# A change to a kernel

A Trainium2 kernel in Tile for eight cores. Each change is traced through the code before it is run; then its result is given, and at the end why.

## The inputs

From the reference program:

~~~python
D_MODEL = 2048
BATCH = 1
SEQ = 128
DEPTH = 2
DEC_BATCH = 1
DEC_SEQ = 512
PAST_LEN = 128
GRID_W = 64
N_DIR = 2
EPS = 1e-6
ROPE_BASE = 10000.0
GLA_HEADS = 6
GLA_DK = 64
GLA_DV = 128
GLA_WIDTH = GLA_HEADS * GLA_DV
GLA_QK_WIDTH = GLA_HEADS * GLA_DK
GLA_LORA = 16
GLA_CHUNK = 64
GLA_GATE_NORM = 16.0
GLA_LOG_DECAY_MIN = -1.0
CM_GROUPS = 4
CM_GROUP_DIM = 128
CM_WIDTH = CM_GROUPS * CM_GROUP_DIM
CM_CHUNK = 128
RW_HEADS = 12
RW_HEAD_DIM = 64
RW_WIDTH = RW_HEADS * RW_HEAD_DIM
RW_DECAY_LORA = 64
RW_ICLR_LORA = 64
RW_GN_EPS = 64e-5
MIX_WIDTH = GLA_WIDTH + CM_WIDTH + RW_WIDTH
SPLIT_SIZES = (GLA_QK_WIDTH, GLA_QK_WIDTH, GLA_WIDTH, GLA_WIDTH, GLA_LORA,
               CM_WIDTH, CM_WIDTH, CM_WIDTH,
               RW_WIDTH, RW_WIDTH, RW_WIDTH, RW_WIDTH, RW_DECAY_LORA, RW_ICLR_LORA)
IN_WIDTH = 7056
kernel_name = 'hybrid_gla_chunkmlp_rwkv7_dit_step'
_first_inputs = setup_float32
_narrow_inputs = setup_float32
~~~

The reference program's inputs, by name, type and shape, before any split over the cores:

~~~text
x_prompt: bfloat16 [1, 128, 2048]
x_sample: bfloat16 [1, 512, 2048]
state_gla: bfloat16 [1, 2, 2, 6, 64, 128]
state_rwkv: bfloat16 [1, 2, 2, 12, 64, 64]
c: bfloat16 [1, 2048]
c_ctx: bfloat16 [2048]
w_mod: bfloat16 [2, 2048, 6144]
b_mod: bfloat16 [2, 6144]
norm_w: bfloat16 [2, 2048]
w_in: bfloat16 [2, 2048, 7056]
w_out: bfloat16 [2, 2048, 2048]
gla_a2: bfloat16 [2, 2, 16, 384]
gla_a_bias: bfloat16 [2, 2, 384]
gla_norm_w: bfloat16 [2, 768]
cm_norm_w: bfloat16 [2, 512]
cm_ws: bfloat16 [2, 4, 128, 128]
cm_bs: bfloat16 [2, 4, 128]
rw_w0: bfloat16 [2, 2, 768]
rw_w2: bfloat16 [2, 2, 64, 768]
rw_a0: bfloat16 [2, 2, 768]
rw_a2: bfloat16 [2, 2, 64, 768]
rw_kk: bfloat16 [2, 768]
rw_ka: bfloat16 [2, 768]
rw_rk: bfloat16 [2, 12, 64]
rw_gn_w: bfloat16 [2, 768]
final_norm_w: bfloat16 [2048]
~~~

## The kernel

This version passes the check below. Parts that the changes do not touch are left out, as marked.

~~~python
import numpy as np
import ml_dtypes
from contextlib import ExitStack
from concourse import mybir
import concourse.bass as bass
ACT = mybir.ActivationFunctionType
ALU = mybir.AluOpType
BF = mybir.dt.bfloat16
F32 = mybir.dt.float32
I32 = mybir.dt.int32
NCORE = 8
T = 640
NT = 5
NCH = 10
HPO = 1200
C0 = float(np.exp(-0.5))
SEGS = ((0, 0, 128), (1, 128, 640))
def input_shard_spec():
    return {}
def _consts():
    p = np.arange(128)
    q = p % 64
    b = p // 64
    same = b[:, None] == b[None, :]
    c = {}
    c["ident"] = np.eye(128)
    c["tri"] = np.concatenate([
        same * (p[:, None] <= p[None, :]), same * (p[:, None] < p[None, :]),
        same * (p[:, None] >= p[None, :]), same * (p[:, None] > p[None, :])], axis=1)
    i = np.arange(64)
    ms = []
    for d in range(2):
        if d == 0:
            st = i[None, :] > q[:, None]
            inc = i[None, :] >= q[:, None]
            sa = i[None, :] < q[:, None]
        else:
            st = i[None, :] < q[:, None]
            inc = i[None, :] <= q[:, None]
            sa = i[None, :] > q[:, None]
        ms += [st, inc, st, inc, sa]
    c["mask"] = np.concatenate(ms, axis=1)
    c["id2"] = (q[:, None] == i[None, :])
# ... lines 44 to 65 left out
    c["cos"] = np.concatenate([cos, cos], axis=0)
    c["sin"] = np.concatenate([sin, sin], axis=0)
    c = {k: c[k] for k in ("ident", "ones", "ones2", "tri", "bo", "cent", "id2", "mask", "eq", "rq", "ek", "rk_", "cos", "sin")}
    off, o = {}, 0
    for k, v in c.items():
        off[k] = (o, v.shape[1])
        o += v.shape[1]
    arr = np.concatenate([v.astype(np.float32) for v in c.values()], axis=1)
    return arr.astype(ml_dtypes.bfloat16), off
def kernel(tc, ins, outs):
    with ExitStack() as es:
        _build(es, tc, ins, outs)
def _build(es, tc, ins, outs):
    nc = tc.nc
    es.enter_context(nc.allow_low_precision(reason="bf16 data"))
    GR = [list(range(NCORE))]
    cst = es.enter_context(tc.sbuf_pool(name="cst", bufs=1))
    wp = es.enter_context(tc.sbuf_pool(name="wp", bufs=1))
    wp2 = es.enter_context(tc.sbuf_pool(name="wp2", bufs=2))
    wm_p = es.enter_context(tc.sbuf_pool(name="wm", bufs=2))
    big = es.enter_context(tc.sbuf_pool(name="bigs", bufs=1))
    st = es.enter_context(tc.sbuf_pool(name="st", bufs=1))
    roR = es.enter_context(tc.sbuf_pool(name="roR", bufs=13))
    roG = es.enter_context(tc.sbuf_pool(name="roG", bufs=12))
    rf = es.enter_context(tc.sbuf_pool(name="rf", bufs=1))
    tp = es.enter_context(tc.sbuf_pool(name="tp", bufs=2))
    t1p = es.enter_context(tc.sbuf_pool(name="t1p", bufs=1))
    pb = es.enter_context(tc.psum_pool(name="pb", bufs=1))
    psm = es.enter_context(tc.psum_pool(name="psm", bufs=4))
    pid = nc.partition_id()
    def tab(vals):
        e = vals[0]
        slope = vals[1] - vals[0]
        if slope:
            e = e + slope * pid
        for j in range(1, 8):
            d = vals[j] - vals[j - 1] - slope
            if d:
                e = e + d * ((pid + (8 - j)) >> 3)
        return nc.s_assert_within(e, min(vals), max(vals), skip_runtime_bounds_check_because="a table over the 8 core indices") if not isinstance(e, int) else e
    def PB(w="R"):
        return pb.tile([128, 1024], F32, name="pb" + w)
    def PS(dt=F32):
        return psm.tile([128, 512 if dt == F32 else 1024], dt, name="pst")
    def V(t, lo, n):
        return t[:, lo:lo + n]
    mm = nc.tensor.matmul
    arr, off = _consts()
    cdram = nc.inline_tensor(arr)
    CW = arr.shape[1]
    C = cst.tile([128, CW], BF, name="C")
    CE = off["tri"][0]
    nc.sync.dma_start(out=C[:, 0:CE], in_=cdram[:, 0:CE])
    def cc_(k, lo=0, n=None):
        o, w = off[k]
        return C[:, o + lo:o + (w if n is None else lo + n)]
    ident = cc_("ident")
    mk = np.zeros((8, 128, 4), np.float32)
    for c in range(8):
        mk[c, :64, 0] = 1.0
        mk[c, 64:, 0] = 1.0 if c >= 4 else 0.0
        mk[c, 64:, 1] = 0.0 if c >= 4 else 1.0
        mk[c, :, 2] = 1.0 if c < 6 else 0.0
        mk[c, :, 3] = 0.0 if c < 6 else 1.0
    mkd = nc.inline_tensor(mk)
    MK = cst.tile([128, 4], F32, name="MK")
    nc.sync.dma_start(out=MK[:], in_=mkd[bass.ds(pid, 1), :, :].rearrange("a p c -> (a p) c"))
    R = list(range(8))
    own64 = [64 * c for c in R]
    sec64 = [256 + 64 * c for c in R]
    glaH = [min(c, 5) for c in R]
    cmG = [128 * max(c - 6, 0) for c in R]
    cmR = [64 * (c ^ 4) for c in R]
    prm = cst.tile([128, 128], BF, name="prm")
    nc.vector.memset(prm[:], 0.0)
    ROW = {}
    rr = [0]
    def addrow(name, n, at=None):
        if at is not None:
            rr[0] = at
        ROW[name] = rr[0]
        rr[0] += n
        return ROW[name]
    def load_wmod(l, parts, r_=None):
        v = ins["w_mod"][l].rearrange("(kt p) n -> p kt n", p=128)
        r_ = {} if r_ is None else r_
        for s in parts:
            t = wm_p.tile([128, 16, 256], BF, name="wmod")
            nc.sync.dma_start(out=t[:], in_=v[:, :, bass.ds(256 * pid + 2048 * s, 256)])
            r_[s] = t
        return r_
    def two(v):
        return v.rearrange("r (a n) -> r a n", n=64)
    def pair_rows(v, r0, n):
        w = v.rearrange("r (g n) -> r g n", n=64)
        nc.scalar.dma_start(out=prm[r0:r0 + n, :].rearrange("r (a n) -> r a n", a=2), in_=w[:, bass.ds(pid, 2, step=4), :])
# ... lines 162 to 172 left out
    xin = st.tile([128, 2, T], BF, name="rh")[:].rearrange("p a b -> p (a b)").rearrange("p (t n) -> p t n", t=NT)
# ... lines 174 to 177 left out
    def late_params():
        r0 = addrow("rw_a0", 4, 64)
        pair_rows(ins["rw_a0"].rearrange("l d n -> (l d) n"), r0, 4)
        for nm in ("rw_kk", "rw_ka", "rw_gn_w"):
            r0 = addrow(nm, 2)
            pair_rows(ins[nm], r0, 2)
        r0 = addrow("rw_rk", 2)
        pair_rows(ins["rw_rk"].rearrange("l h n -> l (h n)"), r0, 2)
# ... lines 186 to 195 left out
    PR = cst.tile([128, 128], F32, name="PR")
    def prm_t(lo, hi_):
        pp_ = PS(BF)
        nc.tensor.transpose(pp_[:, 0:64], prm[lo:hi_, :], ident[lo:hi_, lo:hi_])
        nc.vector.tensor_copy(PR[:, lo:hi_], pp_[:, 0:64])
    prm_t(0, 64)
    def col(name, i=0):
        r = ROW[name] + i
        return PR[:, r:r + 1]
    t4 = [0, 0, 0, 0, 1, 1, 1, 1]
    oG = [0 if c < 6 else c - 5 for c in R]
    def offs(a, second):
        return tab([a + 64 * c for c in R]), tab(second)
    WSPEC = {
# ... lines 210 to 224 left out
    WORD = ["WA", "LO", "K", "R", "V", "QK", "GV", "RG", "GG"]
    def load_win(l, names, d=None, gate=None):
        v = ins["w_in"][l].rearrange("(kt p) n -> p kt n", p=128)
        d = {} if d is None else d
        for nm in names:
            t = wp.tile([128, 16, 16 if nm == "LO" else 128], BF, name="w" + nm)
            if gate is not None:
                gate(t)
                gate = None
            for lo, n, f in WSPEC[nm]:
                o = f()
                src = v[:, :, o:o + n] if isinstance(o, int) else v[:, :, bass.ds(o, n)]
                nc.sync.dma_start(out=t[:, :, lo:lo + n], in_=src)
            d[nm] = t
        return d
    def load_wout(l, gate=None):
        t = wp.tile([128, 8, 2, 256], BF, name="wout")
        v = ins["w_out"][l]
        if gate is not None:
            gate(t)
        cs = bass.ds(256 * pid, 256)
        nc.sync.dma_start(out=t[:, 0:6, 1, :], in_=v[0:768, cs].rearrange("(s p) n -> p s n", p=128))
        nc.sync.dma_start(out=t[:, 6:8, 1, :], in_=v[768:1024, cs].rearrange("(s p) n -> p s n", p=128))
        nc.sync.dma_start(out=t[0:64, :, 0, :], in_=v[1280:1792, cs].rearrange("(s p) n -> p s n", p=64))
        nc.sync.dma_start(out=t[64:128, 0:4, 0, :], in_=v[1024:1280, cs].rearrange("(s p) n -> p s n", p=64))
        nc.sync.dma_start(out=t[64:128, 4:8, 0, :], in_=v[1792:2048, cs].rearrange("(s p) n -> p s n", p=64))
        return t
    def load_small(l, eng):
        d = {}
        W2 = wp2.tile([128, 2, 128], BF, name="W2")
        A2 = wp2.tile([128, 2, 128], BF, name="A2")
# ... lines 256 to 263 left out
        GA2 = wp2.tile([128, 2, 64], BF, name="GA2")
        o = bass.ds(tab([64 * h for h in glaH]), 64)
        eng.dma_start(out=GA2[0:16], in_=ins["gla_a2"][l].rearrange("d r n -> r d n")[:, :, o])
        eng.dma_start(out=GA2[16:17], in_=ins["gla_a_bias"][l:l + 1][:, :, o])
        BSG = wp2.tile([128, 128], BF, name="BSG")
        gG = bass.ds(tab([max(c - 6, 0) for c in R]), 1)
        gR = bass.ds(tab([(c ^ 4) >> 1 for c in R]), 1)
        eng.dma_start(out=BSG[:], in_=ins["cm_bs"][l, gG, :].to_broadcast([128, 128]))
        BSR = wp2.tile([128, 128], BF, name="BSR")
        eng.dma_start(out=BSR[:], in_=ins["cm_bs"][l, gR, :].to_broadcast([128, 128]))
        WS = t1p.tile([128, 2, 128], BF, name="WS")
        eng.dma_start(out=WS[:, 0, :], in_=ins["cm_ws"][l, gG, :, :].rearrange("a i j -> (a i) j"))
        eng.dma_start(out=WS[:, 1, :], in_=ins["cm_ws"][l, gR, :, :].rearrange("a i j -> (a i) j"))
        SI = t1p.tile([128, 2, 128], BF, name="SI")
        nc.gpsimd.memset(SI[:], 0.0)
        for lo, b0 in ((0, [c for c in R]), (64, [4 + c for c in R])):
            eng.dma_start(out=SI[lo:lo + 64, :, lo:lo + 64],
                                in_=ins["state_rwkv"][0, l, :, bass.ds(tab(b0), 1), :, :].rearrange("d a v k -> v (d a) k"))
        SGI = wp2.tile([128, 128], BF, name="SGI")
        for d_ in range(2):
            eng.dma_start(out=SGI[64 * d_:64 * d_ + 64, :],
                                in_=ins["state_gla"][0, l, d_, bass.ds(tab(glaH), 1), :, :].rearrange("a k v -> (a k) v"))
        d.update(W2=W2, A2=A2, GA2=GA2, BSG=BSG, BSR=BSR, SGI=SGI, WS=WS, SI=SI)
        return d
    def derive(l, d):
        WS, SI, BSG, BSR = d["WS"], d["SI"], d["BSG"], d["BSR"]
        p = PS(BF)
        WST = wp2.tile([128, 2, 128], BF, name="WST")
        for i in range(2):
            nc.tensor.transpose(p[:, i * 128:(i + 1) * 128], WS[:, i, :], ident)
        nc.any.tensor_copy(WST[:].rearrange("p a n -> p (a n)"), p[:, 0:256])
        p = PS(BF)
        for i in range(2):
            nc.tensor.transpose(p[:, i * 128:(i + 1) * 128], SI[:, i, :], ident)
        SIT = wp2.tile([128, 2, 128], BF, name="SIT")
        nc.any.tensor_copy(SIT[:].rearrange("p a n -> p (a n)"), p[:, 0:256])
        PC = wp2.tile([128, 16], F32, name="PC")
        ka = col("rw_ka", l)
        nc.vector.tensor_scalar(PC[:, 0:1], ka, 0.5, None, ALU.mult)
        nc.vector.tensor_scalar(PC[:, 1:2], ka, -0.5, 1.0, ALU.mult, ALU.add)
        for d_ in range(2):
            nc.vector.tensor_scalar(PC[:, 2 + d_:3 + d_], col("rw_a0", 2 * l + d_), 0.5, None, ALU.mult)
        nc.vector.tensor_tensor(PC[:, 4:5], col("rw_gn_w", l), MK[:, 0:1], ALU.mult)
        nc.vector.tensor_tensor(PC[:, 5:6], col("cmR", l), MK[:, 1:2], ALU.mult)
        nc.vector.tensor_tensor(PC[:, 6:7], col("gla_norm", l), MK[:, 2:3], ALU.mult)
        nc.vector.tensor_tensor(PC[:, 7:8], col("cmG", l), MK[:, 3:4], ALU.mult)
        RKB = wp2.tile([128, 128], BF, name="RKB")
        nc.vector.tensor_tensor(PC[:, 8:9], col("rw_rk", l), MK[:, 0:1], ALU.mult)
        nc.vector.tensor_scalar(RKB[:], cc_("bo"), PC[:, 8:9], None, ALU.mult)
        nc.vector.tensor_scalar(BSG[:], BSG[:], MK[:, 3:4], None, ALU.mult)
        nc.vector.tensor_scalar(BSR[:], BSR[:], MK[:, 1:2], None, ALU.mult)
        d.update(WST=WST, SIT=SIT, PC=PC, RKB=RKB)
    xT = cst.tile([128, 2, T], F32, name="xT")
    for j in range(2):
        p = PS(BF)
        for t in range(NT):
            nc.tensor.transpose(p[:, t * 128:(t + 1) * 128], xin[:, t, j * 128:(j + 1) * 128], ident)
        nc.vector.tensor_copy(xT[:, j, :], p[:, 0:T])
    cr = ROW["cond"]
    sc_t = cst.tile([128, 32], F32, name="sc_t")
    nc.scalar.activation(sc_t[:], PR[:, cr:cr + 32], ACT.Tanh, scale=0.5)
    nc.vector.tensor_scalar(sc_t[:], sc_t[:], 0.5, 0.5, ALU.mult, ALU.add)
    SC = cst.tile([128, 2, 16], BF, name="SC")
    nc.vector.tensor_tensor(SC[:].rearrange("p a k -> p (a k)"), sc_t[:], PR[:, cr:cr + 32], ALU.mult)
    MOD = [cst.tile([128, 6, 2], F32, name=f"mod{l}") for l in range(2)]
    def modulation(l, wmod, parts):
        M = MOD[l]
        for s in parts:
            p = PS()
            for j in range(2):
                for kt in range(16):
# ... lines 335 to 344 left out
    def rsqrt_small(ps, n, scale, eps, op=ALU.add):
        xs = tp.tile([128, 10], F32, name="rs_x")
        y = tp.tile([128, 10], F32, name="rs_y")
        nc.vector.tensor_scalar(xs[:, 0:n], ps, scale, eps, ALU.mult, op)
        nc.gpsimd.tensor_tensor(y[:, 0:n], xs[:, 0:n], NHALF[:, 0:n], ALU.pow)
        return y
    def rsqrt_act(ps, n, scale, eps_ap):
        xs = tp.tile([128, 10], F32, name="rq_x")
        y = tp.tile([128, 10], F32, name="rq_y")
        nc.scalar.activation(xs[:, 0:n], ps, ACT.Sqrt, scale=scale, bias=eps_ap)
        nc.vector.reciprocal(y[:, 0:n], xs[:, 0:n])
        return y
    def stats(pieces, nh, rhs_n):
        p = PS()
        for t in range(NT):
            for i, (sq, rhs) in enumerate(pieces):
                mm(p[:, t * nh:(t + 1) * nh], lhsT=sq[:, t * 128:(t + 1) * 128], rhs=rhs,
                   start=i == 0, stop=i == len(pieces) - 1)
        return p[:, 0:NT * nh]
    def bcast(y, nh, which="R"):
        rep = tp.tile([128, NT, 128], BF, name="rep")
        w = 128 // nh
        nc.vector.tensor_copy(rep[:].rearrange("p t (h w) -> p (t h) w", w=w),
                              y[:, 0:NT * nh].unsqueeze(2).to_broadcast([128, NT * nh, w]))
        p = PB(which)
        for t in range(NT):
            mm(p[:, t * 128:(t + 1) * 128], lhsT=rep[:, t, :], rhs=ident, start=True, stop=True)
        return p[:, 0:T]
    def gather(dst, src, pat, tag):
        with tc.collective(replica_groups=GR, shared_outs=[dst], sems=1) as cc:
            (recv,) = cc.sems
            inc = cc.remote_dma_broadcast_einops(dst, src, remote_sem=recv, repeat=pat)
            cc.wait_inc(recv, inc, acquire=[dst])
    def rms(tag):
        sq = [sb("xsq0"), sb("xsq1")]
        for j in range(2):
            nc.scalar.activation(sq[j], xT[:, j, :], ACT.Square)
        p = stats([(sq[0], cc_("ones", 0, 1)), (sq[1], cc_("ones", 0, 1))], 1, 1)
        mine = tp.tile([128, NT], F32, name="ssm")
        every = tp.tile([128, 8, NT], F32, name="sse")
        nc.vector.tensor_copy(mine[:], p)
        gather(every[:], mine[:], "R p j -> S p R j", tag)
        tot = tp.tile([128, NT], F32, name="sst")
# ... lines 388 to 390 left out
    MT = cst.tile([128, 2, NCH, 128], BF, name="MT")
    nc.gpsimd.memset(MT[:], 0.0)
    ZB = cst.tile([128, 128], BF, name="ZB")
    nc.gpsimd.memset(ZB[:], 0.0)
    SH = cst.tile([128, 2, 80], BF, name="SH")
# ... lines 396 to 398 left out
    EPS = cst.tile([128, 2], F32, name="EPS")
    nc.gpsimd.memset(EPS[:, 0:1], 1e-6)
    nc.gpsimd.memset(EPS[:, 1:2], 64e-5)
    NHALF = cst.tile([128, 10], F32, name="NHALF")
    nc.gpsimd.memset(NHALF[:], -0.5)
    lnq = cst.tile([128, 1], F32, name="lnq")
    nc.gpsimd.memset(lnq[:], float(np.log(0.125)))
    def make_h(l, M, gate1=None, gate2=None):
        hT = big.tile([128, 8, 2, T], BF, name="xch")
# ... lines 408 to 410 left out
        h = st.tile([128, 2, T], BF, name="OM")
        for j in range(2):
            tmp = sb("htmp", dt=F32)
            nc.vector.tensor_tensor(tmp[:], xT[:, j, :], bc, ALU.mult)
            for cd, a, b in SEGS:
# ... lines 416 to 425 left out
    KTO = list(range(0, 16, 2)) + list(range(1, 16, 2))
    def gproj(hT, w, n, which):
        p = PB(which)
        for i, kt in enumerate(KTO):
            for a, b in ((0, 512), (512, T)):
                mm(p[0:n, a:b], lhsT=w[:, kt, 0:n], rhs=hT[:, kt // 2, kt % 2, a:b], start=i == 0, stop=i == 15)
            if i % 4 == 3:
                yield
        return p[0:n, 0:T]
    def shp(t, shape):
        if len(shape) == 2:
            return t[:]
        if len(shape) == 3:
            return t[:].rearrange("p (a b) -> p a b", a=shape[1])
        return t[:].rearrange("p (a b c) -> p a b c", a=shape[1], b=shape[2])
    def sb(name, shape=(128, T), dt=BF):
        if dt == F32:
            return shp(rf.tile([128, T], F32, name="rf"), shape)
        return shp(roR.tile([128, T], BF, name="roR"), shape)
    def sg(name, shape=(128, T)):
        return shp(roG.tile([128, T], BF, name="roG"), shape)
    def sk(name, shape=(128, T), dt=BF):
        return st.tile(list(shape), dt, name=name)
    def acp(out, in_):
        nc.scalar.activation(out, in_, ACT.Copy)
    def vcp(out, in_):
        nc.vector.tensor_copy(out, in_)
    ps_ = [slice(0, 64), slice(64, 128)]
    tri = [cc_("tri", 256 * d, 256) for d in range(2)]
    def silu_gate(p, tg, g, o):
        nc.scalar.activation(tg, p, ACT.Tanh, scale=0.5)
        nc.scalar.activation(g, p, ACT.Copy, scale=0.5)
        nc.vector.scalar_tensor_tensor(o, tg, 1.0, g, ALU.add, ALU.mult)
    def cm(vT, sqs, wst, bs, nw, rows, vcols, vt, out, u):
        p = PS(BF)
        for t in range(NT):
            nc.tensor.transpose(p[:, t * 128:(t + 1) * 128], vT[:, t * 128:(t + 1) * 128], ident)
        y = rsqrt_small(stats(sqs, 1, 1), NT, 1.0 / 128.0, 1e-6)
        nc.vector.tensor_tensor(vt, p[:, 0:T].rearrange("p (t n) -> p t n", n=128),
                                y[:, 0:NT].unsqueeze(2).to_broadcast([128, NT, 128]), ALU.mult)
        yield
        p = PB("G")
        for t in range(NT):
            mm(p[rows, t * 128:(t + 1) * 128], lhsT=vt[:, t, vcols], rhs=wst, start=True, stop=True)
        nc.vector.scalar_tensor_tensor(out[rows, :].rearrange("p (t n) -> p t n", n=128),
                                       p[rows, 0:T].rearrange("p (t n) -> p t n", n=128), nw[rows, :],
                                       bs[rows, :].unsqueeze(1).to_broadcast([bs[rows, :].shape[0], NT, 128]),
                                       ALU.mult, ALU.add)
        nc.vector.tensor_tensor(out[rows, :], out[rows, :], u[rows, :], ALU.mult)
        yield
    hi = slice(64, 128)
    def layer(l, hT, W, S, M, wout, wm, wm_next, S_next):
        PC = S["PC"]
        OMT = sk("OM", (128, 2, T))
        OM = [OMT[:, 0, :], OMT[:, 1, :]]
        SM = sk("SM", (128, 256))
        k, r, v, kkn, bon, rg = sk("k"), sk("r"), sk("v"), sk("kkn"), sk("bon"), sk("rg")
        ALS = sk("ALS", (128, 2, T))
        box = {}
        def run(g):
            while True:
                try:
                    next(g)
                except StopIteration as e:
                    return e.value
        def glgen():
# ... lines 492 to 494 left out
            acp(qk[:], p)
            p = PB("G")
            for t in range(NT):
                mm(p[:, t * 128:(t + 1) * 128], lhsT=ALS[0:17, 1, t * 128:(t + 1) * 128],
                   rhs=S["GA2"][0:17].rearrange("p d n -> p (d n)"), start=True, stop=True)
            yield
            ez = sg("ez")
# ... lines 502 to 510 left out
            VG = sg("VG", (128, NT, 128))
            p = PB("G")
            for t in range(NT):
                for d in range(2):
                    mm(p[ps_[d], t * 128:(t + 1) * 128], lhsT=la[:, t, d * 64:(d + 1) * 64], rhs=tri[d][:, 0:128],
                       start=True, stop=True)
            yield
            eb, enb = sg("eb"), sg("enb")
# ... lines 519 to 523 left out
            nc.scalar.activation(enb[:], p[:, 0:T], ACT.Exp, scale=-1.0)
            p = PS(BF)
            for t in range(NT):
                nc.tensor.transpose(p[:, t * 128:(t + 1) * 128], gv[:, t * 128:(t + 1) * 128], ident)
# ... lines 528 to 530 left out
            for e_, r_, ex in (("eq", "rq", eb), ("ek", "rk_", enb)):
                t1, t2 = sg("rt1"), sg("rt2")
                p = PB("G")
                for a, b in ((0, 512), (512, T)):
                    mm(p[:, a:b], lhsT=cc_(e_), rhs=qk[:, a:b], start=True, stop=True)
                nc.vector.tensor_tensor(t1[:], p[:, 0:T], cc_("cos"), ALU.mult)
                yield
                p = PB("G")
                for a, b in ((0, 512), (512, T)):
                    mm(p[:, a:b], lhsT=cc_(r_), rhs=qk[:, a:b], start=True, stop=True)
                nc.vector.tensor_tensor(t2[:], p[:, 0:T], cc_("sin"), ALU.mult)
                nc.gpsimd.tensor_tensor(t1[:], t1[:], t2[:], ALU.add)
# ... lines 543 to 561 left out
            for d in range(2):
                p = PS()
                for t in range(NT):
                    for q in range(2):
                        cs = slice(t * 128 + q * 64, t * 128 + q * 64 + 64)
                        mm(p[ps_[q], t * 64:(t + 1) * 64], lhsT=kg[ps_[d], cs], rhs=qt[ps_[d], cs], start=True, stop=True)
                nc.vector.tensor_tensor(AGm[:, d], p[:, 0:320].rearrange("p (t n) -> p t n", n=64),
                                        cc_("mask", 320 * d + 64, 64).unsqueeze(1).to_broadcast([128, NT, 64]), ALU.mult)
                yield
            KTT = sg("KTT", (128, NT, 128))
            p = PS(BF)
            for t in range(NT):
                nc.tensor.transpose(p[:, t * 128:(t + 1) * 128], kg[:, t * 128:(t + 1) * 128], ident)
            acp(KTT.rearrange("p t n -> p (t n)"), p[:, 0:T])
            yield
            NG = sk("NG", (128, NCH, 128))
            for q in range(2):
                for t in range(NT):
                    c = 2 * t + q
                    p = PS()
                    mm(p[:, 0:128], lhsT=KTT[ps_[q], t, :], rhs=VG[ps_[q], t, :], start=True, stop=True)
                    nc.scalar.activation(NG[:, c, :], p[:, 0:128], ACT.Copy, scale=eg[:, c:c + 1])
                    if t % 2:
                        yield
            SG = sk("SG", (128, NCH, 128))
# ... lines 587 to 606 left out
            for q in range(2):
                p = PS()
                for t in range(NT):
                    c = 2 * t + q
                    cs = slice(c * 64, c * 64 + 64)
                    po = p[:, t * 64:(t + 1) * 64]
                    mm(po, lhsT=SG[:, c, :], rhs=qt[:, cs], start=True, stop=False)
                    for d in range(2):
                        mm(po, lhsT=VG[ps_[q], t, :], rhs=AGm[ps_[q], d, t, :], start=False, stop=d == 1)
                pv = p[:, 0:320].rearrange("p (t n) -> p t n", n=64)
                vcp(og.rearrange("p (t q n) -> p t q n", q=2, n=64)[:, :, q, :], pv)
                nc.scalar.activation(osq.rearrange("p (t q n) -> p t q n", q=2, n=64)[:, :, q, :], pv, ACT.Square)
                yield
            y = rsqrt_small(stats([(osq, cc_("ones", 0, 1))], 1, 1), NT, 1.0 / 128.0, 1e-6)
            on = sg("on")
            nc.vector.scalar_tensor_tensor(on[:], og[:], PC[:, 6:7], bcast(y, 1, "G"), ALU.mult, ALU.mult)
            yield
            sqv = sg("cms")
            nc.gpsimd.tensor_tensor(sqv[:], qk[:], qk[:], ALU.mult)
            yield
            cmg = sg("cmo")
            yield from cm(qk, [(sqv, cc_("ones", 0, 1))], S["WST"][:, 0, :], S["BSG"], PC[:, 7:8], slice(0, 128),
                          slice(0, 128), sg("cmvt", (128, NT, 128)), cmg, gv)
            nc.vector.tensor_tensor(on[:], on[:], cmg[:], ALU.add)
            nc.vector.tensor_tensor(OM[1], on[:], gg[:], ALU.mult)
            OT = big.tile([128, 8, 2, T], BF, name="xch")
            box["OT"] = OT
            gather(OT[:, :, 1, :], OM[1], "R p f -> S p R f", f"og{l}")
            yield
            sq1, sq2 = sg("cms1"), sg("cms2")
            nc.vector.tensor_tensor(sq1[hi, :], k[hi, :], k[hi, :], ALU.mult)
            nc.vector.tensor_tensor(sq2[hi, :], v[hi, :], v[hi, :], ALU.mult)
            yield
            cmo = sg("cmo2")
            yield from cm(k, [(sq1[hi, :], cc_("ones", 0, 1)[hi, :]), (sq2[hi, :], cc_("ones", 0, 1)[hi, :])],
                          S["WST"][:, 1, :], S["BSR"], PC[:, 5:6], hi, hi, sg("cmvt", (128, NT, 128)), cmo, r)
            box["cmo"] = cmo
            yield
            if wm_next is not None:
                modulation(l + 1, wm_next, (1,))
                yield
                derive(l + 1, S_next)
        gen = glgen()
        hp = ExitStack()
        hp.enter_context(tc.high_priority(HPO))
        def fill(n=1):
            with tc.high_priority(-HPO):
                for _ in range(n):
                    try:
                        next(gen)
                    except StopIteration:
                        return False
            return True
        hs8 = sk("rh", (128, 2, T))[:].rearrange("p a f -> p (a f)").rearrange("p (r a f) -> p r a f", r=8, a=2)
        for j in range(2):
            vcp(hs8[:, :, j, :], hT[:, :, j, bass.ds(80 * pid, 80)])
        pw = PS()
        for i, kt in enumerate(KTO):
            mm(pw[:, 0:80], lhsT=W["WA"][:, kt, :], rhs=hs8[:, kt // 2, kt % 2, :], start=i == 0, stop=i == 15)
        for i, kt in enumerate(KTO):
            mm(pw[0:16, 128:208], lhsT=W["LO"][:, kt, :], rhs=hs8[:, kt // 2, kt % 2, :], start=i == 0, stop=i == 15)
        nc.scalar.activation(SH[0:64, 0, :], pw[0:64, 0:80], ACT.Tanh)
        vcp(SH[64:128, 1, :], pw[64:128, 0:80])
        vcp(SH[0:16, 1, :], pw[0:16, 128:208])
        gather(ALS[:].rearrange("p a (r f) -> p a r f", r=8), SH[:], "R p a f -> S p a R f", f"sh{l}")
        p = run(gproj(hT, W["K"], 128, "G"))
        acp(k[:], p)
        sqk = sb("sqk")
        nc.scalar.activation(sqk[:], p, ACT.Square, scale=col("rw_kk", l))
        nc.vector.tensor_scalar(kkn[:], p, col("rw_kk", l), None, ALU.mult)
        def w2(d):
            p = PB()
            for t in range(NT):
                mm(p[:, t * 128:(t + 1) * 128], lhsT=ALS[0:65, 0, t * 128:(t + 1) * 128], rhs=S["W2"][0:65, d, :],
                   start=True, stop=True)
            tw = sb("tw", dt=F32)
            nc.scalar.activation(tw[:], p[:, 0:T], ACT.Tanh, scale=0.5)
            lw = sb("lw", (128, NT, 128))
            nc.vector.tensor_scalar(lw.rearrange("p t n -> p (t n)"), tw[:], -0.5 * C0, -0.5 * C0, ALU.mult, ALU.add)
            return lw
        def a2(d):
            p = PB()
            for a, b in ((0, 512), (512, T)):
                mm(p[:, a:b], lhsT=S["A2"][64:128, d, :], rhs=ALS[64:128, 1, a:b], start=True, stop=True)
            ti = sb("ti")
            nc.scalar.activation(ti[:], p[:, 0:T], ACT.Tanh, scale=0.5, bias=PC[:, 2 + d:3 + d])
            kf = sb("kf")
            nc.vector.tensor_scalar(kf[:], ti[:], PC[:, 0:1], PC[:, 1:2], ALU.mult, ALU.add)
            nc.vector.tensor_scalar(ti[:], ti[:], -0.5, -0.5, ALU.mult, ALU.add)
            nc.vector.tensor_tensor(kf[:], k[:], kf[:], ALU.mult)
            return ti, kf
        y = rsqrt_small(stats([(sqk, cc_("ones2"))], 2, 2), 10, 1.0, 1e-24, ALU.max)
        pr = run(gproj(hT, W["R"], 128, "R"))
        acp(r[:], pr)
        nc.vector.tensor_tensor(kkn[:], kkn[:], bcast(y, 2), ALU.mult)
        pr = run(gproj(hT, W["V"], 128, "G"))
        LW = [w2(0)]
        IK = [a2(0)]
        acp(v[:], pr)
        fill(4)
        VT = sk("VT", (128, NT, 128))
        p = PS(BF)
        for t in range(NT):
            nc.tensor.transpose(p[:, t * 128:(t + 1) * 128], v[:, t * 128:(t + 1) * 128], ident)
        acp(VT[:].rearrange("p t n -> p (t n)"), p[:, 0:T])
        AR, BT, KT, EE = [], [], [], []
        ARA = sk("ar", (128, 2, 2, T))
        for d in range(2):
            ti, kd = IK[d]
            lw = LW[d]
            nc.vector.tensor_tensor(ti[:], kkn[:], ti[:], ALU.mult)
            pi = PB()
            for t in range(NT):
                mm(pi[:, t * 128:(t + 1) * 128], lhsT=lw[:, t, :], rhs=tri[d][:, 0:128], start=True, stop=True)
            eL, eN, eP = sb("eL"), sb("eN"), sb("eP")
            ee = sk(f"ee{d}", (128, NCH), F32)
# ... lines 723 to 726 left out
            fill(3)
            pe = PB()
            for t in range(NT):
                mm(pe[:, t * 128:(t + 1) * 128], lhsT=lw[:, t, :], rhs=tri[d][:, 128:256], start=True, stop=True)
            nc.scalar.activation(eP[:], pe[:, 0:T], ACT.Exp)
            ar = ARA[:, d]
# ... lines 733 to 747 left out
        MA = [sk(f"ma{t}", (128, 2, 2, 320)) for t in range(NT)]
        X = [sk(f"x{t}", (128, 4, 128)) for t in range(NT)]
        TOK = [sk(f"tok{t}", (128, 2, 2, 128)) for t in range(NT)]
# ... lines 751 to 753 left out
        def stA(t):
            ts = slice(t * 128, (t + 1) * 128)
            x, tok, ma = X[t], TOK[t], MA[t]
            for d in range(2):
                for h in range(2):
                    hs = ps_[h]
                    p = PS()
                    for q in range(2):
                        c0 = t * 128 + q * 64
                        cs = slice(c0, c0 + 64)
                        po = p[ps_[q], :]
                        mm(po[:, 0:128].rearrange("p (a n) -> p a n", a=2), lhsT=BT[d][hs, cs], rhs=AR[d][hs, :, cs],
                           start=True, stop=True)
                        mm(po[:, 128:256].rearrange("p (a n) -> p a n", a=2), lhsT=KT[d][hs, cs], rhs=AR[d][hs, :, cs],
                           start=True, stop=True)
                        mm(po[:, 256:320], lhsT=AR[d][hs, 0, cs], rhs=BT[d][hs, cs], start=True, stop=True)
                    nc.vector.tensor_tensor(ma[:, d, h, :], p[:, 0:320], cc_("mask", 320 * d, 320), ALU.mult)
                p = PS(BF)
                nc.tensor.transpose(p[:, 0:128], AR[d][:, 0, ts], ident)
                nc.tensor.transpose(p[:, 128:256], BT[d][:, ts], ident)
# ... lines 774 to 778 left out
        def stV(t):
            p = PS()
            for d in range(2):
                for h in range(2):
                    u = d * 2 + h
                    for q in range(2):
                        mm(p[ps_[q], u * 64:(u + 1) * 64], lhsT=MA[t][ps_[q], d, h, 128:192],
                           rhs=VT[ps_[q], t, h * 64:(h + 1) * 64], start=True, stop=True)
            acp(X[t][:, :, 64:128], p[:, 0:256].rearrange("p (u n) -> p u n", u=4))
        def stR(t, i):
            if i == 1:
                mav = MA[t][:].rearrange("p d h n -> p (d h) n")
                Q = [[mav[ps_[q], u, 256:320] for u in range(4)] for q in range(2)]
                QT = [[mav[ps_[q], u, 0:64] for u in range(4)] for q in range(2)]
            else:
                Q = [[QNs[t][ps_[q], u, 0, :] for u in range(4)] for q in range(2)]
                QT = [[QNs[t][ps_[q], u, 1, :] for u in range(4)] for q in range(2)]
            if i > 1:
                p2 = PS()
                for u in range(4):
                    for q in range(2):
                        mm(p2[ps_[q], u * 64:(u + 1) * 64], lhsT=Q[q][u], rhs=TTs[t][ps_[q], u, :], start=True, stop=True)
            if i < 6:
                p = PS()
                pv = p[:, 0:512].rearrange("p (u a n) -> p u a n", u=4, a=2)
                for u in range(4):
                    for q in range(2):
                        mm(pv[ps_[q], u, 0, :], lhsT=QT[q][u], rhs=Q[q][u], start=True, stop=True)
                        if i < 5:
                            mm(pv[ps_[q], u, 1, :], lhsT=Q[q][u], rhs=QT[q][u], start=True, stop=True)
                if i < 5:
                    acp(QNs[t][:].rearrange("p u a n -> p (u a n)"), p[:, 0:512])
# ... lines 811 to 815 left out
        def stX(t):
            p = PS()
            for u in range(4):
                for q in range(2):
                    mm(p[ps_[q], u * 128:(u + 1) * 128], lhsT=TTs[t][ps_[q], u, :], rhs=X[t][ps_[q], u, :], start=True, stop=True)
            acp(X[t][:].rearrange("p u n -> p (u n)"), p[:, 0:512])
        def stM(t):
            p = PB("R")
            pv = p[:].rearrange("p (q a d n) -> p q a d n", q=2, a=4, d=2)
            for q in range(2):
                for d in range(2):
                    for h in range(2):
                        u = 2 * d + h
                        mm(pv[ps_[h], q, 0, d, :], lhsT=X[t][ps_[q], u, 0:64], rhs=MA[t][ps_[q], d, h, 64:128], start=True, stop=True)
                        mm(pv[ps_[h], q, 1, d, :], lhsT=X[t][ps_[q], u, 0:64], rhs=TOK[t][ps_[q], d, 0, h * 64:(h + 1) * 64],
                           start=True, stop=True)
            ts = slice(t * 128, t * 128 + 128)
            for d in range(2):
                nc.vector.tensor_tensor(rh[:, d, ts].rearrange("p (q n) -> p q n", q=2), pv[:, :, 0, d, :],
                                        AR[d][:, 1, ts].rearrange("p (q n) -> p q n", q=2), ALU.add)
            for h in range(2):
                nc.vector.tensor_tensor(MT[ps_[h], :, 2 * t:2 * t + 2, h * 64:(h + 1) * 64].rearrange("p d q n -> p q d n"),
                                        pv[ps_[h], :, 1], cc_("id2")[ps_[h], :].unsqueeze(1).unsqueeze(1).to_broadcast([64, 2, 2, 64]),
                                        ALU.add)
        torder = [0, 1, 4, 2, 3]
        stages = [stA, stV] + [(lambda t, i=i: stR(t, i)) for i in range(1, 7)] + [stX, stM]
        for s_ in range(NT + len(stages) - 1):
            for j in range(NT):
                g = s_ - j
                if 0 <= g < len(stages):
                    stages[g](torder[j])
                    fill(1)
        p = PB()
        for a, b in ((0, 512), (512, T)):
            mm(p[:, a:b], lhsT=S["RKB"][:], rhs=ks[:, a:b], start=True, stop=True)
        nc.vector.tensor_tensor(bon[:], v[:], p[:, 0:T], ALU.mult)
        yp = [PS(), PS()]
        for q in range(2):
            mm(yp[q][:, 0:320], lhsT=ZB[:], rhs=cc_("cos", 0, 320), start=True, stop=False)
            for t in range(NT):
                for d in range(2):
                    for h in range(2):
                        ph = yp[q][ps_[h], t * 64:(t + 1) * 64]
                        mm(ph, lhsT=X[t][ps_[q], 2 * d + h, 64:128], rhs=MA[t][ps_[q], d, h, 64:128], start=False, stop=False)
                        mm(ph, lhsT=VT[ps_[q], t, h * 64:(h + 1) * 64], rhs=MA[t][ps_[q], d, h, 192:256],
                           start=False, stop=False)
        def inter(c):
            cs = slice(c * 64, c * 64 + 64)
            for d in range(2):
                mm(yp[c % 2][:, (c // 2) * 64:(c // 2) * 64 + 64], lhsT=SS[:, d, c, :], rhs=rh[:, d, cs],
                   start=False, stop=d == 1 and c < 2)
        SS = sk("SS", (128, 2, NCH, 128))
        SF = sk("SF", (128, 2, 128))
        for d in range(2):
            for first, n in ((0, 2), (2, 8)):
                order = list(range(first, first + n))
                if d == 1:
                    order = order[::-1]
                if first == 0:
                    nc.vector.memset(SS[:, d, order[0], :], 0.0)
                else:
                    vcp(SS[:, d, order[0], :], S["SIT"][:, d, :])
        def sstep(d, c, dst):
            t, q = c // 2, c % 2
            p = PS()
            mm(p[:, 0:128], lhsT=ZB[:], rhs=ZB[:], start=True, stop=False)
            for h in range(2):
                po = p[ps_[h], h * 64:(h + 1) * 64]
                mm(po, lhsT=TOK[t][ps_[q], d, 0, h * 64:(h + 1) * 64], rhs=X[t][ps_[q], 2 * d + h, 64:128],
                   start=False, stop=False)
                mm(po, lhsT=TOK[t][ps_[q], d, 1, h * 64:(h + 1) * 64], rhs=VT[ps_[q], t, h * 64:(h + 1) * 64],
                   start=False, stop=False)
            mm(p[:, 0:128], lhsT=MT[:, d, c, :], rhs=SS[:, d, c, :], start=False, stop=True)
            nc.vector.tensor_scalar(dst, p[:, 0:128], EE[d][:, c:c + 1], None, ALU.mult)
        for d in range(2):
# ... lines 891 to 894 left out
            fill(1)
        done = set()
        for i in range(7):
            for d in range(2):
                c, c2 = (2 + i, 3 + i) if d == 0 else (9 - i, 8 - i)
                sstep(d, c, SS[:, d, c2, :])
                fill(1)
            if i >= 3:
                for c in ([5, 6] if i == 3 else [8 - i, 3 + i]):
                    if c >= 2 and c <= 9 and c not in done:
                        done.add(c)
                        inter(c)
        for c in range(10):
            if c not in done:
                inter(c)
        p = PS(BF)
        for d in range(2):
            nc.tensor.transpose(p[:, d * 128:(d + 1) * 128], SF[:, d, :], ident)
        for h in range(2):
            acp(SM[ps_[h], 0:128].rearrange("p (d n) -> p d n", d=2),
                p[ps_[h], 0:256].rearrange("p (d n) -> p d n", d=2)[:, :, h * 64:(h + 1) * 64])
        while fill(1):
            pass
        nc.gpsimd.tensor_tensor(bon[hi, :], bon[hi, :], box["cmo"][hi, :], ALU.add)
        yb = sb("yb")
        for q in range(2):
            (acp if q else vcp)(yb.rearrange("p (t q n) -> p t q n", q=2, n=64)[:, :, q, :],
                                yp[q][:, 0:320].rearrange("p (t n) -> p t n", n=64))
        p = PB()
        yc, ysq = sb("yc"), sb("ysq")
        for e in range(2):
            mm(p[:, 512 * e:512 * e + 320], lhsT=cc_("cent"), rhs=yb[:, 320 * e:320 * e + 320], start=True, stop=True)
        for e in range(2):
            vcp(yc[:, 320 * e:320 * e + 320], p[:, 512 * e:512 * e + 320])
            nc.scalar.activation(ysq[:, 320 * (1 - e):320 * (1 - e) + 320], p[:, 512 * (1 - e):512 * (1 - e) + 320], ACT.Square)
        y = rsqrt_act(stats([(ysq, cc_("ones2"))], 2, 2), 10, 1.0 / 64.0, EPS[:, 1:2])
        yn = sb("yn")
        nc.vector.scalar_tensor_tensor(yn[:], yc[:], PC[:, 4:5], bcast(y, 2), ALU.mult, ALU.mult)
        nc.vector.tensor_tensor(yn[:], yn[:], bon[:], ALU.add)
        nc.vector.tensor_tensor(OM[0], yn[:], rg[:], ALU.mult)
        OT = box["OT"]
        hp.close()
        gather(OT[:, :, 0, :], OM[0], "R p f -> S p R f", f"or{l}")
        SA = sk("SS", (128, 2, NCH, 128))[:].rearrange("p a b c -> p (a b c)")[:, 0:2048].rearrange("p (r n) -> p r n", r=8)
        gather(SA, SM[:], "R p n -> S p R n", f"s{l}")
        for d in range(2):
            nc.sync.dma_start(out=outs[3][0, l, d, 0:8].rearrange("h v k -> v h k"), in_=SA[0:64, :, d * 64:(d + 1) * 64])
            nc.sync.dma_start(out=outs[3][0, l, d, 8:12].rearrange("h v k -> v h k"), in_=SA[64:128, 4:8, d * 64:(d + 1) * 64])
            nc.sync.dma_start(out=outs[2][0, l, d].rearrange("h k v -> k h v"), in_=SA[ps_[d], 0:6, 128:256])
        pp = [PB("R"), PB("G")]
        for sl, j in ((1, 0), (1, 1), (0, 0), (0, 1)):
            for kt in range(8):
                for a, b in ((0, 512), (512, T)):
                    mm(pp[j][:, a:b], lhsT=wout[:, kt, sl, j * 128:(j + 1) * 128], rhs=OT[:, kt, sl, a:b],
                       start=sl == 1 and kt == 0, stop=sl == 0 and kt == 7)
        for j in range(2):
            for cd, a, b in SEGS:
# ... lines 952 to 956 left out
    def gate1(t):
        vcp(C[0:1, CE:CE + 1], t[0:1, 0:1])
        nc.sync.dma_start(out=C[:, CE:CW], in_=cdram[:, CE:CW])
        load_win(0, WORD[:2], win0)
    def gate2(h):
        load_win(0, WORD[2:], win0, lambda t: vcp(t[0:1, 0, 0:1], h[0:1, 1, T - 1:T]))
        late["wout0"] = load_wout(0)
        load_wmod(0, (2,), wmod0)
        load_wmod(1, (0,), wmod1)
        late["S1"] = load_small(1, nc.sync)
        load_wmod(1, (1,), wmod1)
        late["win1"] = load_win(1, WORD)
        load_wmod(1, (2,), wmod1)
    hT0 = make_h(0, MOD[0], gate1, gate2)
    prm_t(64, 128)
    derive(0, S0)
    layer(0, hT0, win0, S0, MOD[0], late["wout0"], wmod0, wmod1, late["S1"])
    def gate3(h):
        late["wout1"] = load_wout(1, lambda t: vcp(t[0:1, 0, 0, 0:1], h[0:1, 1, T - 1:T]))
    hT1 = make_h(1, MOD[1], None, gate3)
    layer(1, hT1, late["win1"], late["S1"], MOD[1], late["wout1"], wmod1, None, None)
    bc, _ = rms("f")
    yT = sk("OM", (128, 2, T))
    for j in range(2):
        nc.vector.scalar_tensor_tensor(yT[:, j, :], xT[:, j, :], col("final", j), bc, ALU.mult, ALU.mult)
    yt = sk("rh", (128, 2, T))[:].rearrange("p a b -> p (a b)").rearrange("p (t n) -> p t n", t=NT)
    for j in range(2):
        p = PS(BF)
        for t in range(NT):
            nc.tensor.transpose(p[:, t * 128:(t + 1) * 128], yT[:, j, t * 128:(t + 1) * 128], ident)
        nc.any.tensor_copy(yt[:, :, j * 128:(j + 1) * 128], p[:, 0:T].rearrange("p (t n) -> p t n", n=128))
    YA = big.tile([128, 8, NT, 256], BF, name="xch")
    gather(YA[:], yt, "R p t n -> S p R t n", "y")
    nc.sync.dma_start(out=outs[0][0].rearrange("p (s n) -> p s n", s=8), in_=YA[:, :, 0, :])
    for t in range(4):
        nc.sync.dma_start(out=outs[1][0, t * 128:(t + 1) * 128, :].rearrange("p (s n) -> p s n", s=8), in_=YA[:, :, t + 1, :])
~~~

## The check

Each version is built for the chip and then run in the instruction-level simulator with its race detector on. The run must end, and the outputs must be finite and agree with the reference within bounds. A version can fail by a data race, a semaphore race, a deadlock, NaN or inf, wrong values, a read of memory that it has not written, or a refusal by the build. The simulator fills memory that was never written with NaN and refuses most reads of bytes that still belong to an earlier tile. Tile gives a tile its slot at its first write; tiles of one tag take their slots in the order in which the code first writes them, while other ready work may be reordered; a deadlock over slots is found when the kernel is built.

## Change 1, to the kernel above

~~~diff
--- before.py
+++ after.py
@@ -12,7 +12,7 @@
 T = 640
 NT = 5
 NCH = 10
-HPO = 1200
+HPO = 1
 C0 = float(np.exp(-0.5))
 SEGS = ((0, 0, 128), (1, 128, 640))
 def input_shard_spec():
@@ -91,7 +91,9 @@
     tp = es.enter_context(tc.sbuf_pool(name="tp", bufs=2))
     t1p = es.enter_context(tc.sbuf_pool(name="t1p", bufs=1))
     pb = es.enter_context(tc.psum_pool(name="pb", bufs=1))
-    psm = es.enter_context(tc.psum_pool(name="psm", bufs=4))
+    psm = es.enter_context(tc.psum_pool(name="psm", bufs=3))
+    psg = es.enter_context(tc.psum_pool(name="psg", bufs=1))
+    inG = [False]
     pid = nc.partition_id()
     def tab(vals):
         e = vals[0]
@@ -106,7 +108,8 @@
     def PB(w="R"):
         return pb.tile([128, 1024], F32, name="pb" + w)
     def PS(dt=F32):
-        return psm.tile([128, 512 if dt == F32 else 1024], dt, name="pst")
+        pool, nm = (psg, "psg") if inG[0] else (psm, "pst")
+        return pool.tile([128, 512 if dt == F32 else 1024], dt, name=nm)
     def V(t, lo, n):
         return t[:, lo:lo + n]
     mm = nc.tensor.matmul
@@ -291,12 +294,12 @@
         WST = wp2.tile([128, 2, 128], BF, name="WST")
         for i in range(2):
             nc.tensor.transpose(p[:, i * 128:(i + 1) * 128], WS[:, i, :], ident)
-        nc.any.tensor_copy(WST[:].rearrange("p a n -> p (a n)"), p[:, 0:256])
+        nc.vector.tensor_copy(WST[:].rearrange("p a n -> p (a n)"), p[:, 0:256])
         p = PS(BF)
         for i in range(2):
             nc.tensor.transpose(p[:, i * 128:(i + 1) * 128], SI[:, i, :], ident)
         SIT = wp2.tile([128, 2, 128], BF, name="SIT")
-        nc.any.tensor_copy(SIT[:].rearrange("p a n -> p (a n)"), p[:, 0:256])
+        nc.vector.tensor_copy(SIT[:].rearrange("p a n -> p (a n)"), p[:, 0:256])
         PC = wp2.tile([128, 16], F32, name="PC")
         ka = col("rw_ka", l)
         nc.vector.tensor_scalar(PC[:, 0:1], ka, 0.5, None, ALU.mult)
@@ -457,10 +460,11 @@
         nc.scalar.activation(g, p, ACT.Copy, scale=0.5)
         nc.vector.scalar_tensor_tensor(o, tg, 1.0, g, ALU.add, ALU.mult)
     def cm(vT, sqs, wst, bs, nw, rows, vcols, vt, out, u):
+        y = rsqrt_small(stats(sqs, 1, 1), NT, 1.0 / 128.0, 1e-6)
+        yield
         p = PS(BF)
         for t in range(NT):
             nc.tensor.transpose(p[:, t * 128:(t + 1) * 128], vT[:, t * 128:(t + 1) * 128], ident)
-        y = rsqrt_small(stats(sqs, 1, 1), NT, 1.0 / 128.0, 1e-6)
         nc.vector.tensor_tensor(vt, p[:, 0:T].rearrange("p (t n) -> p t n", n=128),
                                 y[:, 0:NT].unsqueeze(2).to_broadcast([128, NT, 128]), ALU.mult)
         yield
@@ -650,12 +654,13 @@
         hp = ExitStack()
         hp.enter_context(tc.high_priority(HPO))
         def fill(n=1):
+            inG[0] = True
             with tc.high_priority(-HPO):
                 for _ in range(n):
-                    try:
-                        next(gen)
-                    except StopIteration:
+                    if next(gen, 0) == 0:
+                        inG[0] = False
                         return False
+            inG[0] = False
             return True
         hs8 = sk("rh", (128, 2, T))[:].rearrange("p a f -> p (a f)").rearrange("p (r a f) -> p r a f", r=8, a=2)
         for j in range(2):
@@ -849,7 +854,8 @@
         for a, b in ((0, 512), (512, T)):
             mm(p[:, a:b], lhsT=S["RKB"][:], rhs=ks[:, a:b], start=True, stop=True)
         nc.vector.tensor_tensor(bon[:], v[:], p[:, 0:T], ALU.mult)
-        yp = [PS(), PS()]
+        ypt = PB("R")
+        yp = [ypt[:, 0:512], ypt[:, 512:1024]]
         for q in range(2):
             mm(yp[q][:, 0:320], lhsT=ZB[:], rhs=cc_("cos", 0, 320), start=True, stop=False)
             for t in range(NT):
@@ -920,7 +926,7 @@
         for q in range(2):
             (acp if q else vcp)(yb.rearrange("p (t q n) -> p t q n", q=2, n=64)[:, :, q, :],
                                 yp[q][:, 0:320].rearrange("p (t n) -> p t n", n=64))
-        p = PB()
+        p = PB("G")
         yc, ysq = sb("yc"), sb("ysq")
         for e in range(2):
             mm(p[:, 512 * e:512 * e + 320], lhsT=cc_("cent"), rhs=yb[:, 320 * e:320 * e + 320], start=True, stop=True)
@@ -984,7 +990,7 @@
         p = PS(BF)
         for t in range(NT):
             nc.tensor.transpose(p[:, t * 128:(t + 1) * 128], yT[:, j, t * 128:(t + 1) * 128], ident)
-        nc.any.tensor_copy(yt[:, :, j * 128:(j + 1) * 128], p[:, 0:T].rearrange("p (t n) -> p t n", n=128))
+        nc.vector.tensor_copy(yt[:, :, j * 128:(j + 1) * 128], p[:, 0:T].rearrange("p (t n) -> p t n", n=128))
     YA = big.tile([128, 8, NT, 256], BF, name="xch")
     gather(YA[:], yt, "R p t n -> S p R t n", "y")
     nc.sync.dma_start(out=outs[0][0].rearrange("p (s n) -> p s n", s=8), in_=YA[:, :, 0, :])
~~~

### Trace

1. The diff, hunk by hunk.
   - `HPO = 1200` becomes `HPO = 1`: the priority offset in `tc.high_priority(HPO)` and `tc.high_priority(-HPO)`.
   - Pools: `psm` goes from 4 buffers to 3; a new PSUM pool `psg` has 1; a flag `inG = [False]` is added.
   - `PS()` allocates from `psg` (tag `psg`) while the flag is set, otherwise from `psm` (tag `pst`).
   - `derive`: the copies of `WST` and `SIT` move from `nc.any` to `nc.vector`.
   - `cm`: `y = rsqrt_small(stats(...))` moves before the transposes, followed by an added `yield`.
   - `fill`: sets and clears `inG`; `next(gen, 0) == 0` replaces the exception.
   - `yp`: two `pst` tiles become two halves of one `PB("R")` tile.
   - The `cent` product: `PB()` becomes `PB("G")`.
   - Final `yt` copy: `nc.any` becomes `nc.vector`.

2. PSUM space. `pb` has tags `pbR` and `pbG`, each `[128, 1024]` F32, that is 4096 bytes or 2 banks per partition: 4 banks. `psm` takes 3 tiles of 2048 bytes and `psg` takes 1 (512 x 4 or 1024 x 2 bytes, the same size in both dtypes). The sum is 4 + 3 + 1 = 8 banks, and the Trainium skill's PSUM page gives 8 banks per partition. It fits exactly.

3. The flag and the generator. Every resumption of `gen` is inside `fill`, which sets `inG[0] = True` first. A bare `yield` returns None; `None == 0` is False, so the loop continues. At exhaustion `next(gen, 0)` returns 0, the flag is cleared, and False is returned. On the normal path the line `inG[0] = False` before `return True` clears it. The generator's return value is unused. Therefore `while fill(1): pass` still ends, and main code never allocates from `psg`.

4. Does the generator hold two `psg` tiles at once? With one slot, a second tile's first write would wait for a reader of the first. In the old `cm`, the transposes wrote `p`, then `stats` wrote another tile, and `p` was read only after `y`: two live tiles. In the new `cm`, `stats` writes a tile, `nc.vector.tensor_scalar(xs[:, 0:n], ps, ...)` reads it for the last time, and only then is `p = PS(BF)` written; `p` is read into `vt` before the next. The hold is one.

5. The other generator uses. `AGm`: for d = 0 and d = 1 a tile is written and read by one `tensor_tensor`. `KTT`: transposed, then read by `acp`. `NG`: ten trips (c = 0, 2, ... 8, then 1, ... 9), each tile read by one activation before the next trip; yields after t = 1 and 3 leave nothing live. `og`: for q = 0 the tile is read by `vcp` and by the Square, then q = 1 starts. The `stats` for `osq` is read by its own `tensor_scalar`. `derive(l + 1, S_next)`: `WST`'s tile is copied out before `SIT`'s is written. `modulation` allocates one tile per s. Parts of lines 335-344, 492-494, 502-510, 528-530, 543-561 and 587-606 are left out; nothing printed shows a second hold.

6. Does `psm` with 3 slots suffice for main code? Holds: `stR` has `p2` and `p`, at most 2; `pw`, `stA`, `stV`, `stX`, `stats`, `sstep` and the SF transpose have one each. The old pair `yp` no longer occupies `pst`. At most 2 of 3 are in use, and each later first write has its slot's predecessor fully read earlier in code order. Outside the layers, `prm_t`, `xT`, `rms`, `derive(0, S0)` and the final transposes hold one.

7. `ypt` in tag `pbR`. Predecessor: `p = PB()` for `RKB`, last read into `bon` on the line before `ypt = PB("R")`. So the slot frees without needing `ypt`. `ypt` is first written by the zero matmul, then by X/VT products and `inter`, and last read by the `yb` copies. Is another `pbR` tile written in between? `sstep` uses `PS()`; `cm` and `bcast(y, 1, "G")` use G; printed generator lines use G only. The next R tile is `bcast(y, 2)`, after `yb`. The 60 printed fills before this point (4, then 3 per direction, then 50 stage fills) carry the generator far past its projections, though its unseen tags are not checkable. No cycle appears in the printed lines.

8. Banks and accumulation inside `ypt`. `ypt[:, 0:512]` is 2048 bytes, the first bank; `ypt[:, 512:1024]` is the second. The skill's PSUM page says `first_mm` clears bits over the bank of the output only. The zero matmul for q = 1 therefore leaves q = 0's bits alone. It writes columns 0:320 over 128 partitions, so later `start=False` products add. Row tiles: bank q receives half-array products only with operands on `ps_[q]`, so rows 0-63 and 64-127 still go to different banks. The full-array `inter` and zero products meet no second half-tile that they did not meet with separate tiles, because the mapping of q to a bank is the same.

9. Reads of `ypt`: q = 0 by VectorE from the first bank, q = 1 by ScalarE from the second. Do they collide? Different banks do not, and Tile orders same-bank pairs of engines within a tensor. `inter` for c = 0 and 1 comes last (done holds 2 to 9 after i = 6), and both copies depend on it.

10. `cent` on `PB("G")`. The last generator tile in G is read before `while fill(1)` returns False, so code order frees it. Writes go to columns 0:320 and 512:832, one bank each. In the first trip VectorE reads bank 0 while ScalarE reads bank 1, then they swap. `pp` then needs R (released after `yn`) and G (released after `ysq`): both are read earlier.

11. `y` across the added `yield` in `cm`. `rs_y` has 2 slots in `tp`. Main's only `rsqrt_small` in the layer is before the first `fill(4)`; the closing one is `rsqrt_act`, tag `rq_y`. The generator itself does not call it again until this `y` is consumed. The slot order holds. For the second call, `sq1[hi]` and `sq2[hi]` are written before `cm` starts, so `stats` reads written bytes.

12. `HPO = 1`. The offsets still nest to 1 - 1 = 0. Could a changed ready order produce a race or a cycle? Tile's dependencies come from accesses, and first writes in a tag keep code order. Each slot wait found above points to accessors earlier in code, so the earliest unfinished instruction can always proceed. All eight cores run one program, so collectives keep one order on each core.

13. Copies on `nc.vector`: bf16 PSUM source, bf16 SBUF destination. The engine reads PSUM of any dtype and writes SBUF; shapes are unchanged (256 columns, and `[128, 5, 128]`).

14. Weighing. No printed line gives a slot cycle, a shared bank hazard or an unwritten read. The riskiest new access is the single `psg` slot in `cm`; it closes on `y = rsqrt_small(stats(sqs, 1, 1), ...)` now preceding `p = PS(BF)`. Next is `ypt` held through the state scan, closed by `PB("G")` in every printed generator line. The remaining risk is in the lines left out. The forecast is a pass.

Verdict before the run: it passes the check (chance of passing: 86 in 100).

### Result

The version passed the check.

## Why change 1 passed

A near version deadlocked:

~~~text
concourse.bass_interp.DeadlockException: Deadlock detected!
Tile wout_2856 (needed by I-2858, InstDMACopy from kernel.py::249) is waiting for a slot of tag 'wout' (without tag= or offset=, a tile's tag is its name) of pool 'wp' (bufs=1); all of that tag's slots are held by wout_387.
Tile psg_1905 (needed by I-1906, InstMatmult from kernel.py::364) is waiting for a slot of tag 'psg' (without tag= or offset=, a tile's tag is its name) of pool 'psg' (bufs=1); all of that tag's slots are held by psg_1899.
If the tiles on a line above must be live at the same time, raise bufs= for their tag or give some of them another tag.
[cut]
~~~

From that version to this one:

~~~diff
--- before.py
+++ after.py
@@ -461,8 +461,9 @@
         nc.vector.scalar_tensor_tensor(o, tg, 1.0, g, ALU.add, ALU.mult)
     def cm(vT, sqs, wst, bs, nw, rows, vcols, vt, out, u):
+        y = rsqrt_small(stats(sqs, 1, 1), NT, 1.0 / 128.0, 1e-6)
+        yield
         p = PS(BF)
         for t in range(NT):
             nc.tensor.transpose(p[:, t * 128:(t + 1) * 128], vT[:, t * 128:(t + 1) * 128], ident)
-        y = rsqrt_small(stats(sqs, 1, 1), NT, 1.0 / 128.0, 1e-6)
         nc.vector.tensor_tensor(vt, p[:, 0:T].rearrange("p (t n) -> p t n", n=128),
                                 y[:, 0:NT].unsqueeze(2).to_broadcast([128, NT, 128]), ALU.mult)
~~~

The rule, from the code and the settled behaviour of Tile: one slot admits one live tile, and a tile of the same tag cannot be first written until the holder's last reader is placed. Inside `fill`, `inG[0]` sends every `PS()` to `psg` with `bufs=1`, so the generator may hold one small PSUM tile. The easiest place to break this is `cm`, where a transposed tile `p` and a `stats` tile both come from `PS()`.

Here `y = rsqrt_small(stats(...))` comes before `p = PS(BF)`. The statistics tile is last read by `nc.vector.tensor_scalar(xs[:, 0:n], ps, ...)`, and only then do the transposes write `p`.

The near version kept `p` first. Its reader, the `vt` product, needs `y`; `y` needs the statistics matmul; that matmul needs the slot held by `p`. The message shows this: psg_1905, needed by a matmul, waits for psg_1899. The ids 1900 to 1904 between them fit the five transposes, so psg_1899 is likely `p`. The wout_2856 line is likely downstream, since `wout_387` is read at the end of the unfinished layer. In the kernel before the change, `psm` with `bufs=4` held both tiles.

The trace in hindsight. The forecast was right. Step 4 decided it: it counts two live tiles in the old `cm` and one in the new, the point on which the near version failed. Recounted: 4 + 3 + 1 = 8 banks; 4 + 6 + 50 = 60 printed fills; `inter` covers 2 to 9 by i = 6. Steps 5, 7 and 12 rested partly on left-out lines or on an order that the scheduler chooses: an unseen second `psg` hold, an unseen `pbR` tile while `ypt` lives, and the ready order under `HPO = 1`. The result settles these for the build and the simulator. No chip run is shown.

To carry over. When part of a kernel is moved to a one-slot PSUM tag, walk each helper it calls and check that each tile's last read does not depend on a later tile of that tag; `cm` needed its statistics before its transposes.
